# A change to a kernel

A Trainium2 kernel in Tile for eight cores. Each change is traced through the code before it is run; then its result is given, and at the end why.

## The inputs

From the reference program:

~~~python
D_MODEL = 1024
BATCH = 1
SEQ = 256
DEPTH = 4
N_MIXERS = 3
FOX_HEADS = 16
FOX_HEAD_DIM = D_MODEL // FOX_HEADS
Q_BLOCK = 128
S5_GROUP = 16
S5_GROUPS = D_MODEL // S5_GROUP
S5_STATE = 64
SCAN_CHUNK = 128
POOL_WINDOWS = (2, 4, 8, 16)
POOL_GROUP = D_MODEL // len(POOL_WINDOWS)
D_FF = ((8 * D_MODEL + 3 * 256 - 1) // (3 * 256)) * 256
DN_ALPHA = (2.0 * DEPTH) ** 0.25
DN_BETA = (8.0 * DEPTH) ** -0.25
LN_EPS = 1e-5
N_FOX = (DEPTH + 2) // 3
N_S5 = (DEPTH + 1) // 3
N_POOL = DEPTH // 3
kernel_name = "fox_s5_pool_interleaved_deepnorm"
_drawn_inputs = setup_float32
def setup_float32(seed: int = 0) -> dict:
    key = jax.random.key(0)
    ks = jax.random.split(key, 32)
    f32 = jnp.float32
    def nrm(k, shape, sc):
        return jax.random.normal(k, shape, f32) * sc
    d = D_MODEL
    a_im_base = math.pi * jnp.arange(S5_STATE, dtype=f32)
    return {
        "x": nrm(ks[0], (BATCH, SEQ, d), 1.0),
        "ln_g": 1.0 + nrm(ks[1], (DEPTH, 2, d), 0.02),
        "ln_b": nrm(ks[2], (DEPTH, 2, d), 0.02),
        "fox_w_qkv": nrm(ks[3], (N_FOX, d, 3 * d), d ** -0.5),
        "fox_w_f": nrm(ks[4], (N_FOX, d, FOX_HEADS), 0.1 * d ** -0.5),
        "fox_b_f": jax.random.uniform(ks[5], (N_FOX, FOX_HEADS), f32, 1.0, 6.0),
        "fox_w_o": nrm(ks[6], (N_FOX, d, d), DN_BETA * d ** -0.5),
        "s5_w_in": nrm(ks[7], (N_S5, d, d), d ** -0.5),
        "s5_a_re": -0.5 + nrm(ks[8], (N_S5, S5_GROUPS, S5_STATE), 0.01),
        "s5_a_im": a_im_base + nrm(ks[9], (N_S5, S5_GROUPS, S5_STATE), 0.01),
        "s5_log_dt": jax.random.uniform(ks[10], (N_S5, S5_GROUPS), f32, math.log(1e-3), math.log(1e-1)),
        "s5_b_re": nrm(ks[11], (N_S5, S5_GROUPS, S5_STATE, S5_GROUP), (2 * S5_GROUP) ** -0.5),
        "s5_b_im": nrm(ks[12], (N_S5, S5_GROUPS, S5_STATE, S5_GROUP), (2 * S5_GROUP) ** -0.5),
        "s5_c_re": nrm(ks[13], (N_S5, S5_GROUPS, S5_GROUP, S5_STATE), S5_STATE ** -0.5),
        "s5_c_im": nrm(ks[14], (N_S5, S5_GROUPS, S5_GROUP, S5_STATE), S5_STATE ** -0.5),
        "s5_d": nrm(ks[15], (N_S5, d), 1.0),
        "s5_w_glu": nrm(ks[16], (N_S5, d, 2 * d), DN_BETA * d ** -0.5),
        "s5_b_glu": nrm(ks[17], (N_S5, 2 * d), 0.02),
        "pool_w_in": nrm(ks[18], (N_POOL, d, d), d ** -0.5),
        "pool_w_grp": nrm(ks[19], (N_POOL, len(POOL_WINDOWS), POOL_GROUP, POOL_GROUP), POOL_GROUP ** -0.5),
        "pool_scale": 1.0 + nrm(ks[20], (N_POOL, d), 0.02),
        "pool_w_out": nrm(ks[21], (N_POOL, d, d), DN_BETA * d ** -0.5),
        "ffn_w1": nrm(ks[22], (DEPTH, d, D_FF), d ** -0.5),
        "ffn_w3": nrm(ks[23], (DEPTH, d, D_FF), d ** -0.5),
        "ffn_w2": nrm(ks[24], (DEPTH, D_FF, d), DN_BETA * D_FF ** -0.5),
    }
def setup_float32(seed=0):
    import zlib
    import numpy as np
    out = dict(_drawn_inputs(seed))
    spreads = {}
    factors = {'fox_w_f': 37.087,
     's5_a_re': 64.0,
     's5_a_im': 64.0,
     's5_log_dt': 64.0,
     's5_b_re': 64.0,
     's5_b_im': 64.0,
     's5_c_re': 64.0,
     's5_c_im': 64.0,
     's5_b_glu': 28.294,
     'pool_scale': 76.324}
    for name, (base, spread) in spreads.items():
        noise = np.random.default_rng([zlib.crc32(name.encode()), seed]).standard_normal(out[name].shape)
        drawn = base * np.exp(spread * noise) if base else spread * noise
        out[name] = __import__('jax').numpy.asarray(drawn.astype(out[name].dtype))
    for name, factor in factors.items():
        out[name] = (out[name] * factor).astype(out[name].dtype)
    return out
def setup_inputs():
    return {k: jnp.asarray(v).astype(jnp.bfloat16) for k, v in setup_float32(0).items()}
~~~

## The kernel

This version passes the check below. Parts that the changes do not touch are left out, as marked.

~~~python
import math
import numpy as np
from concourse import bass, mybir
BF = mybir.dt.bfloat16
F32 = mybir.dt.float32
AF = mybir.ActivationFunctionType
ALU = mybir.AluOpType
AX = mybir.AxisListType
ALPHA = 8.0 ** 0.25
EPS = 1e-5
NEG = -1e30
def input_shard_spec():
    a = ("core_a", "core_b", "hbm")
    return {
        "ln_g": (None, None, a),
        "ln_b": (None, None, a),
        "fox_w_f": (None, None, a),
        "fox_b_f": (None, a),
        "fox_w_o": (None, None, a),
        "s5_w_in": (None, None, a),
        "s5_a_re": (None, a, None),
        "s5_a_im": (None, a, None),
# ... lines 23 to 33 left out
    }
def _band_tables():
    t = np.arange(256)
    out = np.zeros((4, 256, 256), np.float32)
    for g in range(4):
        w = 2 << g
        s = t[:, None]
        tt = t[None, :]
        inside = (s <= tt) & (s > tt - w)
        out[g] = inside / np.minimum(tt + 1, w) - (s == tt)
    return out
def kernel(tc, ins, outs):
    nc = tc.nc
    G = [list(range(8))]
    x = ins["x"]
    MT = [(0, 128), (128, 128), (256, 96)]
# ... lines 50 to 57 left out
    band_dram = nc.inline_tensor(_band_tables().astype(bf))
# ... lines 59 to 61 left out
    mg_dram = nc.inline_tensor(m2.reshape(128, 128))
    kk_dram = nc.inline_tensor(np.broadcast_to(np.arange(65, dtype=np.float32), (128, 65)).copy())
    pid = nc.partition_id()
    with tc.sbuf_pool(name="w", bufs=1) as wp, tc.sbuf_pool(name="t", bufs=2) as tp, tc.psum_pool(name="ps", bufs=1) as pp:
        cnt = [0]
        def psum(tag, bufs, shape=(128, 512), dt=F32):
            cnt[0] += 1
            return pp.tile(list(shape), dt, name=f"ps{tag}{cnt[0]}", tag=tag, bufs=bufs)
        def pA():
            return psum("A", 3)
        def pB():
            return psum("B", 2)
        def pC():
            return psum("C", 2)
        def pT():
            return psum("D", 1, (128, 1024), BF)
        def tmp(shape, dt, tag, bufs=2):
            cnt[0] += 1
            return tp.tile(list(shape), dt, name=f"{tag}{cnt[0]}", tag=tag, bufs=bufs)
        def wt(shape, dt, name):
            return wp.tile(list(shape), dt, name=name)
        cst = wt([128, 512], BF, "cst")
        nc.sync.dma_start(out=cst[:], in_=cdram[:, :])
        ident, ntri, nones, maskneg = (cst[:, 128 * i : 128 * i + 128] for i in range(4))
        xs = tmp([128, 2, 1024], BF, "big", 1)
        nc.sync.dma_start(out=xs[:], in_=x[0].rearrange("(h p) d -> p h d", p=128))
        wq, wf, bfr, wo = [], [], [], []
        for i in range(2):
            wq.append(wt([128, 8, 3, 128], BF, f"wq{i}"))
            wf.append(wt([128, 8, 2], BF, f"wf{i}"))
            bfr.append(wt([128, 2], BF, f"bfr{i}"))
            wo.append(wt([128, 8, 128], BF, f"wo{i}"))
        def load_fox(i):
            for q in range(3):
                nc.sync.dma_start(
                    out=wq[i][:, :, q, :],
                    in_=ins["fox_w_qkv"][i].rearrange("(p j) c -> p j c", j=8)[:, :, bass.ds(pid * 128 + q * 1024, 128)],
                )
            nc.sync.dma_start(out=wf[i][:], in_=ins["fox_w_f"][i].rearrange("(p j) c -> p j c", j=8))
            nc.sync.dma_start(out=bfr[i][:], in_=ins["fox_b_f"][i : i + 1].partition_broadcast(128) if False else ins["fox_b_f"][i : i + 1, :].broadcast_to([128, 2]))
            nc.sync.dma_start(out=wo[i][:], in_=ins["fox_w_o"][i].rearrange("(p j) c -> p j c", j=8))
        w1 = [wt([128, 8, 352], BF, f"w1_{i}") for i in range(4)]
        w3 = [wt([128, 8, 352], BF, f"w3_{i}") for i in range(4)]
        w2 = [wt([128, 3, 1024], BF, f"w2_{i}") for i in range(4)]
        def load_ffn(i):
            nc.sync.dma_start(out=w1[i][:], in_=ins["ffn_w1"][i].rearrange("(p j) c -> p j c", j=8))
            nc.sync.dma_start(out=w3[i][:], in_=ins["ffn_w3"][i].rearrange("(p j) c -> p j c", j=8))
            nc.sync.dma_start(out=w2[i][:, 0:2, :], in_=ins["ffn_w2"][i][0:256, :].rearrange("(k p) c -> p k c", p=128))
            nc.sync.dma_start(out=w2[i][0:96, 2, :], in_=ins["ffn_w2"][i][256:352, :])
        load_fox(0)
        xo = wt([128, 2, 128], BF, "xo")
        nc.sync.dma_start(out=xo[:], in_=x[0].rearrange("(h p) d -> p h d", p=128)[:, :, bass.ds(pid * 128, 128)])
        gbrow = wt([128, 2, 8, 128], BF, "gbrow")
        nc.sync.dma_start(out=gbrow[:, 0, :, :], in_=ins["ln_g"][:, :, :].rearrange("l s d -> (l s) d").rearrange("(o a) d -> o a d", o=1).broadcast_to([128, 8, 128]))
        nc.sync.dma_start(out=gbrow[:, 1, :, :], in_=ins["ln_b"][:, :, :].rearrange("l s d -> (l s) d").rearrange("(o a) d -> o a d", o=1).broadcast_to([128, 8, 128]))
        gb16 = wt([16, 128], BF, "gb16")
        nc.sync.dma_start(out=gb16[0:8, :], in_=ins["ln_g"][:, :, :].rearrange("l s d -> (l s) d"))
        nc.sync.dma_start(out=gb16[8:16, :], in_=ins["ln_b"][:, :, :].rearrange("l s d -> (l s) d"))
        load_ffn(0)
        win5 = wt([128, 8, 128], BF, "win5")
        nc.sync.dma_start(out=win5[:], in_=ins["s5_w_in"][0].rearrange("(p j) c -> p j c", j=8))
        par = {}
        for nm in ("s5_a_re", "s5_a_im"):
            par[nm] = wt([128, 4], BF, nm)
            nc.sync.dma_start(out=par[nm][:], in_=ins[nm][0].rearrange("(gp g2) p -> (g2 p) gp", g2=2))
        par["dt"] = wt([128, 4], BF, "logdt")
        for g2 in range(2):
            nc.sync.dma_start(
                out=par["dt"][64 * g2 : 64 * g2 + 64, :],
                in_=ins["s5_log_dt"][0:1, :].rearrange("o (gp g2) -> o g2 gp", g2=2)[:, g2, :].broadcast_to([64, 4]),
            )
        for nm in ("s5_b_re", "s5_b_im"):
            par[nm] = wt([128, 4, 16], BF, nm)
            nc.sync.dma_start(out=par[nm][:], in_=ins[nm][0].rearrange("(gp g2) p c -> (g2 p) gp c", g2=2))
        for nm in ("s5_c_re", "s5_c_im"):
            par[nm] = wt([128, 2, 64], BF, nm)
            for g2 in range(2):
                nc.sync.dma_start(out=par[nm][:, g2, :], in_=ins[nm][0].rearrange("g c p -> (g c) p"))
        dsk = wt([128, 1], BF, "dsk")
        nc.sync.dma_start(out=dsk[:], in_=ins["s5_d"][0:1, :].rearrange("o d -> d o"))
        mgm = wt([128, 128], F32, "mgm")
        nc.sync.dma_start(out=mgm[:], in_=mg_dram[:, :])
        kk = wt([128, 65], F32, "kk")
        nc.sync.dma_start(out=kk[:], in_=kk_dram[:, :])
        wglu = wt([128, 8, 2, 128], BF, "wglu")
        bglu = wt([128, 2, 128], BF, "bglu")
        for q in range(2):
            nc.sync.dma_start(
                out=wglu[:, :, q, :],
                in_=ins["s5_w_glu"][0].rearrange("(p j) c -> p j c", j=8)[:, :, bass.ds(pid * 128 + q * 1024, 128)],
            )
            nc.sync.dma_start(out=bglu[:, q, :], in_=ins["s5_b_glu"][0:1, bass.ds(pid * 128 + q * 1024, 128)].broadcast_to([128, 128]))
        load_ffn(1)
        winp = wt([128, 8, 128], BF, "winp")
        nc.sync.dma_start(out=winp[:], in_=ins["pool_w_in"][0].rearrange("(p j) c -> p j c", j=8))
        band = wt([128, 2, 256], BF, "band")
        nc.sync.dma_start(out=band[:], in_=band_dram[bass.ds(pid // 2, 1), :, :].rearrange("o (k p) t -> p (o k) t", p=128))
        wgrp = tmp([128, 4, 2, 256], BF, "big", 1)
        nc.sync.dma_start(out=wgrp[:], in_=ins["pool_w_grp"][0].rearrange("g (k p) d -> p g k d", p=128))
        wout = wt([128, 8, 128], BF, "wout")
        nc.sync.dma_start(out=wout[:], in_=ins["pool_w_out"][0].rearrange("(k p) c -> p k c", p=128))
        psc = wt([128, 8], BF, "psc")
        nc.sync.dma_start(out=psc[:], in_=ins["pool_scale"][0].rearrange("(k p) -> p k", p=128))
        load_ffn(2)
        load_fox(1)
        load_ffn(3)
        ah = [None, None]
        x0 = [wt([128, 8, 128], BF, f"x0_{h}") for h in range(2)]
        for h in range(2):
            tt = pT()
            for k in range(8):
                nc.tensor.transpose(tt[:, k * 128 : k * 128 + 128], xs[:, h, k::8], ident)
# ... lines 174 to 177 left out
        negh = wt([128, 1], F32, "negh")
        nc.vector.memset(negh[:], -0.5)
        gbcol = wt([128, 16], F32, "gbcol")
        t_ = pT()
        nc.tensor.transpose(t_[:, 0:16], gb16[:, :], ident[0:16, 0:16])
        nc.vector.tensor_copy(gbcol[:], t_[:, 0:16])
        def pack(name, n):
            return [[wt([128, 8, 128], BF, f"{name}{i}_{h}") for h in range(2)] for i in range(n)]
        hT = pack("hT", 4) * 2
        ex = pack("ex", 2) * 2
        rc = pack("rc", 2) * 2
        sr = [[wt([128, 8, 2], F32, f"sr{i}_{h}") for h in range(2)] for i in range(8)]
# ... lines 190 to 193 left out
        PJ = "R (a j) f -> S (R a) j f"
        NAT = "R p f -> S p R f"
        def gather(dst, src, pat):
            sem = cc.sems[nsem[0]]
            nsem[0] += 1
            kw = {"sizes": {"j": 8}} if "j" in pat else {}
            inc = cc.remote_dma_broadcast_einops(dst[:], src[:], remote_sem=sem, repeat=pat, **kw)
            cc.wait_inc(sem, inc, acquire=[dst[:]])
        def alltoall(dst, src):
            sem = cc.sems[nsem[0]]
            nsem[0] += 1
            inc = cc.remote_dma_broadcast_einops(dst[:], src[:], remote_sem=sem, rearrange="R p S f -> S p R f")
            cc.wait_inc(sem, inc, acquire=[dst[:]])
        def ln(st, h, zps):
            zsb = tmp([128, 128], F32, "zsb", 3)
            sq = tmp([128, 128], F32, "sq", 1)
            s2 = tmp([128, 2], F32, "s2", 3)
            nc.vector.scalar_tensor_tensor(out=zsb[:], in0=zps, scalar=1.0, in1=ah[h][:], op0=ALU.mult, op1=ALU.add, accum_out=s2[:, 0:1])
            nc.scalar.activation(out=sq[:], in_=zsb[:], func=AF.Square, accum_out=s2[:, 1:2])
            gather(sr[st][h], s2, NAT)
            sm = tmp([128, 2], F32, "sm", 3)
            mu = tmp([128, 4], F32, "mu", 3)
            nc.vector.tensor_reduce(out=sm[:], in_=sr[st][h][:].rearrange("p r k -> p k r"), axis=AX.X, op=ALU.add)
            nc.vector.tensor_scalar(out=mu[:, 0:1], in0=sm[:, 0:1], scalar1=1.0 / 1024, scalar2=None, op0=ALU.mult)
            nc.vector.scalar_tensor_tensor(out=mu[:, 1:2], in0=mu[:, 0:1], scalar=1.0, in1=mu[:, 0:1], op0=ALU.mult, op1=ALU.mult)
            nc.vector.scalar_tensor_tensor(out=mu[:, 2:3], in0=sm[:, 1:2], scalar=1.0 / 1024, in1=mu[:, 1:2], op0=ALU.mult, op1=ALU.subtract)
            nc.vector.tensor_scalar(out=mu[:, 2:3], in0=mu[:, 2:3], scalar1=EPS, scalar2=None, op0=ALU.add)
            nc.gpsimd.tensor_tensor(out=mu[:, 3:4], in0=mu[:, 2:3], in1=negh[:], op=ALU.pow)
            zh = tmp([128, 128], BF, "zh", 3)
            nc.vector.tensor_scalar(out=zh[:], in0=zsb[:], scalar1=mu[:, 0:1], scalar2=mu[:, 3:4], op0=ALU.subtract, op1=ALU.mult)
            t1 = tmp([128, 128], F32, "t1", 2)
            if st == 7:
                nc.vector.tensor_tensor(out=t1[:], in0=zh[:], in1=gbrow[:, 0, st, :], op=ALU.mult)
                ho = tmp([128, 128], BF, "ho", 2)
                nc.vector.tensor_tensor(out=ho[:], in0=t1[:], in1=gbrow[:, 1, st, :], op=ALU.add)
                gather(hT[st][h], ho, NAT)
                nc.sync.dma_start(out=outs[0][0][h * 128 : h * 128 + 128, :], in_=hT[st][h][:].rearrange("p r f -> p (r f)"))
                return
            tt = pT()
            nc.tensor.transpose(tt[:, 0:128], zh[:], ident)
            hs = tmp([128, 128], BF, "hs", 3)
            nc.scalar.activation(out=hs[:], in_=tt[:, 0:128], func=AF.Identity, scale=gbcol[:, st : st + 1], bias=gbcol[:, 8 + st : 9 + st])
            gather(hT[st][h], hs, PJ)
            nc.vector.tensor_tensor(out=t1[:], in0=zh[:], in1=gbrow[:, 0, st, :], op=ALU.mult)
            nc.vector.tensor_tensor(out=t1[:], in0=t1[:], in1=gbrow[:, 1, st, :], op=ALU.add)
            a_ = tmp([128, 128], F32, f"ah{h}", 2)
            nc.vector.tensor_scalar(out=a_[:], in0=t1[:], scalar1=ALPHA, scalar2=None, op0=ALU.mult)
            ah[h] = a_
        def ffn(i, h):
            hin = hT[2 * i][h]
            hid = tmp([128, 3, 128], BF, "hid", 2)
            for m, (m0, mn) in enumerate(MT):
                ps = pA()
                for k in range(8):
                    nc.tensor.matmul(ps[0:mn, 0:128], lhsT=w1[i][:, k, m0 : m0 + mn], rhs=hin[:, k, :], start=k == 0, stop=k == 7)
                for k in range(8):
                    nc.tensor.matmul(ps[0:mn, 128:256], lhsT=w3[i][:, k, m0 : m0 + mn], rhs=hin[:, k, :], start=k == 0, stop=k == 7)
                s = tmp([128, 128], F32, "silu", 3)
                nc.scalar.activation(out=s[0:mn, :], in_=ps[0:mn, 0:128], func=AF.Silu)
                nc.vector.tensor_tensor(out=hid[0:mn, m, :], in0=s[0:mn, :], in1=ps[0:mn, 128:256], op=ALU.mult)
            y = tmp([128, 8, 128], BF, "y", 2)
            for n in range(2):
                ps = pB()
                for k, (m0, mn) in enumerate(MT):
                    nc.tensor.matmul(ps[:], lhsT=hid[0:mn, k, :], rhs=w2[i][0:mn, k, n * 512 : n * 512 + 512], start=k == 0, stop=k == 2)
                dst = y[:, n * 4 : n * 4 + 4, :].rearrange("p s f -> p (s f)")
                if n == 0:
                    nc.scalar.copy(out=dst, in_=ps[:])
                else:
                    nc.vector.tensor_copy(dst, ps[:])
            alltoall(rc[i][h], y)
            zp = pC()
            for r in range(8):
                nc.tensor.matmul(zp[:, 0:128], lhsT=ident, rhs=rc[i][h][:, r, :], start=r == 0, stop=r == 7)
            ln(2 * i + 1, h, zp[:, 0:128])
        fk, fv, fl = {}, {}, {}
        def fox(i, layer, h, hin):
# ... lines 271 to 310 left out
            for e in range(2):
                S = pA()
# ... lines 313 to 320 left out
                P = tmp([128, 256], BF, "P", 3)
# ... lines 322 to 327 left out
                PT = tmp([128, 256], BF, "PT", 3)
# ... lines 329 to 335 left out
            for e in range(2):
                for b in range(h + 1):
                    nc.tensor.matmul(po[:, 0:128], lhsT=fv[i][b][:, e, :], rhs=pe[e][:, b * 128 : b * 128 + 128], start=n == 0, stop=n == tot - 1)
                    n += 1
            o = tmp([128, 128], BF, "osb", 2)
            nc.vector.tensor_copy(o[:], po[:, 0:128])
            gather(ex[layer][h], o, PJ)
            zp = pC()
            for k in range(8):
                nc.tensor.matmul(zp[:, 0:128], lhsT=ex[layer][h][:, k, :], rhs=wo[i][:, k, :], start=k == 0, stop=k == 7)
            ln(2 * layer, h, zp[:, 0:128])
        TWO_PI = 2 * math.pi
        MAGIC = 12582912.0
        def s5_params():
            V = nc.vector
            P4 = lambda n: wt([128, 4], F32, n)
            are, aim, dt = P4("are"), P4("aim"), P4("dtt")
            V.tensor_copy(are[:], par["s5_a_re"][:])
# ... lines 354 to 358 left out
            nc.scalar.activation(out=mag[:], in_=ard[:], func=AF.Exp)
            def reduce_angle(dst, src, shift, scratch):
                V.tensor_scalar(out=dst, in0=src, scalar1=shift, scalar2=None, op0=ALU.add)
                V.tensor_scalar(out=scratch, in0=dst, scalar1=1.0 / TWO_PI, scalar2=MAGIC, op0=ALU.mult, op1=ALU.add)
                V.tensor_scalar(out=scratch, in0=scratch, scalar1=-MAGIC, scalar2=None, op0=ALU.add)
                V.scalar_tensor_tensor(out=dst, in0=scratch, scalar=-6.28125, in1=dst, op0=ALU.mult, op1=ALU.add)
                V.scalar_tensor_tensor(out=dst, in0=scratch, scalar=-(TWO_PI - 6.28125), in1=dst, op0=ALU.mult, op1=ALU.add)
                V.tensor_scalar(out=dst, in0=dst, scalar1=3.141592, scalar2=-3.141592, op0=ALU.min, op1=ALU.max)
# ... lines 367 to 409 left out
            bb = lambda t: t[:].rearrange("p (g o) -> p g o", o=1).broadcast_to([128, 4, 16])
            def cmul(outr, outi, sr_, si_, xr, xi, u1):
                V.tensor_tensor(out=outr, in0=xr, in1=bb(sr_), op=ALU.mult)
                V.tensor_tensor(out=u1, in0=xi, in1=bb(si_), op=ALU.mult)
                V.tensor_tensor(out=outr, in0=outr, in1=u1, op=ALU.subtract)
                V.tensor_tensor(out=outi, in0=xi, in1=bb(sr_), op=ALU.mult)
                V.tensor_tensor(out=u1, in0=xr, in1=bb(si_), op=ALU.mult)
                V.tensor_tensor(out=outi, in0=outi, in1=u1, op=ALU.add)
            BL = wt([128, 4, 2, 4, 16], F32, "BL")
# ... lines 419 to 423 left out
            BD = wt([128, 4, 2, 128], BF, "BD")
# ... lines 425 to 432 left out
            BT = wt([128, 4, 2, 128], BF, "BT")
# ... lines 434 to 438 left out
            CR = wt([128, 2, 128], F32, "CR")
# ... lines 440 to 444 left out
            KA = wt([128, 5, 2, 128], BF, "KA")
# ... lines 446 to 463 left out
            KL = wt([128, 4, 128], BF, "KL")
# ... lines 465 to 474 left out
            df = wt([128, 1], F32, "df")
            V.tensor_copy(df[:], dsk[:])
            V.scalar_tensor_tensor(out=KL[:, 0, :], in0=ident, scalar=df[:], in1=KL[:, 0, :], op0=ALU.mult, op1=ALU.add)
            up = wt([128, 4, 4, 64], BF, "s5up")
            nc.gpsimd.memset(up[:], 0.0)
            return dict(ang=ang, scr=scr, up=up, M4=M4, sinT=sinT, cosT=cosT, BT=BT, KA=KA, KL=KL)
        def s5():
            V = nc.vector
            layer = 1
            u = wt([128, 4, 64], BF, "s5u")
            up = s5p["up"]
            for h in range(2):
                ps = pA()
                for k in range(8):
                    nc.tensor.matmul(ps[:, 0:128], lhsT=win5[:, k, :], rhs=hT[1][h][:, k, :], start=k == 0, stop=k == 7)
                V.tensor_copy(u[:, :, 32 * h : 32 * h + 32], ps[:, 0:128].rearrange("p (n s) -> p s n", s=4))
                for gp in range(4):
                    sl = slice(32 * gp, 32 * gp + 32)
                    dst, src = up[sl, :, gp, 32 * h : 32 * h + 32], ps[sl, 0:128].rearrange("p (n s) -> p s n", s=4)
                    if gp % 2:
                        V.tensor_copy(dst, src)
                    else:
                        nc.scalar.copy(out=dst, in_=src)
            X = [pA(), pA()]
            for r in range(2):
                for s in range(4):
                    nc.tensor.matmul(X[r][:, 0:256], lhsT=s5p["BT"][:, 3 - s, r, :], rhs=up[:, s, :, :].rearrange("p g n -> p (g n)"), start=s == 0, stop=s == 3)
            cosT, sinT = s5p["cosT"], s5p["sinT"]
            c1, s1 = cosT[:, :, 1:65], sinT[:, :, 1:65]
            c0, s0 = cosT[:, :, 0:64], sinT[:, :, 0:64]
# ... lines 505 to 523 left out
            E = [wt([128, 4, 64], BF, f"E{r}") for r in range(2)]
# ... lines 525 to 530 left out
            Y = pA()
            for t in range(4):
                for s in range(t + 1):
                    nc.tensor.matmul(Y[:, t * 64 : t * 64 + 64], lhsT=s5p["KL"][:, t - s, :], rhs=u[:, s, :], start=s == 0, stop=False, skip_group_check=True)
                for gp in range(4):
                    sl = slice(32 * gp, 32 * gp + 32)
                    for r in range(2):
                        nc.tensor.matmul(Y[sl, t * 64 : t * 64 + 64], lhsT=s5p["KA"][:, t + 1, r, sl], rhs=E[r][:, gp, :], start=False, stop=r == 1, tile_position=(0, 32 * gp), skip_group_check=True)
            for h in range(2):
                ge = tmp([128, 128], BF, "ge", 2)
                nc.scalar.activation(
                    out=ge[:].rearrange("p (n s) -> p s n", s=4),
                    in_=Y[:, 0:256].rearrange("p (s n) -> p s n", s=4)[:, :, 32 * h : 32 * h + 32],
                    func=AF.Gelu_apprx_tanh,
                )
                gather(ex[layer][h], ge, PJ)
                pg = pB()
                for k in range(8):
                    nc.tensor.matmul(pg[:, 0:256], lhsT=ex[layer][h][:, k, :], rhs=wglu[:, k, :, :].rearrange("p a b -> p (a b)"), start=k == 0, stop=k == 7)
                vg = tmp([128, 256], F32, "vg", 2)
                V.tensor_tensor(out=vg[:], in0=pg[:, 0:256], in1=bglu[:].rearrange("p a b -> p (a b)"), op=ALU.add)
                sg = tmp([128, 128], F32, "sg", 2)
                nc.scalar.activation(out=sg[:], in_=vg[:, 128:256], func=AF.Tanh, scale=0.5)
                V.scalar_tensor_tensor(out=sg[:], in0=sg[:], scalar=1.0, in1=vg[:, 0:128], op0=ALU.add, op1=ALU.mult)
                V.tensor_scalar(out=sg[:], in0=sg[:], scalar1=0.5, scalar2=None, op0=ALU.mult)
                ln(2 * layer, h, sg[:])
        def pool_params():
            V = nc.vector
            pscf = wt([128, 8], F32, "pscf")
            V.tensor_copy(pscf[:], psc[:])
            wos = wt([128, 8, 128], BF, "wos")
            for k in range(8):
                V.tensor_scalar(out=wos[:, k, :], in0=wout[:, k, :], scalar1=pscf[:, k : k + 1], scalar2=None, op0=ALU.mult)
            weff = wt([128, 8, 128], BF, "weff")
            for g in range(4):
                wT = tmp([128, 2, 2, 128], BF, "wgT", 2)
                tt = pT()
                for kc in range(2):
                    for kd in range(2):
                        nc.tensor.transpose(tt[:, (kd * 2 + kc) * 128 : (kd * 2 + kc) * 128 + 128], wgrp[:, g, kc, kd * 128 : kd * 128 + 128], ident)
                nc.scalar.copy(out=wT[:].rearrange("p a b c -> p (a b c)"), in_=tt[:, 0:512])
                pw = pC()
                for kc in range(2):
                    for kd in range(2):
                        nc.tensor.matmul(pw[:, kc * 128 : kc * 128 + 128], lhsT=wT[:, kd, kc, :], rhs=wos[:, g * 2 + kd, :], start=kd == 0, stop=kd == 1)
                V.tensor_copy(weff[:, 2 * g : 2 * g + 2, :].rearrange("p a b -> p (a b)"), pw[:, 0:256])
            return weff
        pu = [wt([128, 128], BF, f"pu{h}") for h in range(2)]
        def pool(h):
            layer = 2
            ps = pA()
            for k in range(8):
                nc.tensor.matmul(ps[:, 0:128], lhsT=hT[3][h][:, k, :], rhs=winp[:, k, :], start=k == 0, stop=k == 7)
            nc.vector.tensor_copy(pu[h][:], ps[:, 0:128])
            pm = pA()
            for b in range(h + 1):
                nc.tensor.matmul(pm[:, 0:128], lhsT=pu[b][:], rhs=band[:, b, h * 128 : h * 128 + 128], start=b == 0, stop=b == h)
            m = tmp([128, 128], BF, "pm", 2)
            nc.scalar.copy(out=m[:], in_=pm[:, 0:128])
            gather(ex[layer][h], m, NAT)
            zp = pC()
            for k in range(8):
                nc.tensor.matmul(zp[:, 0:128], lhsT=ex[layer][h][:, k, :], rhs=weff[:, k, :], start=k == 0, stop=k == 7)
            ln(2 * layer, h, zp[:, 0:128])
        for h in range(2):
            fox(0, 0, h, x0[h])
        s5p = s5_params()
        for h in range(2):
            ffn(0, h)
        s5()
        weff = pool_params()
        for h in range(2):
            ffn(1, h)
        for h in range(2):
            pool(h)
        for h in range(2):
            ffn(2, h)
        for h in range(2):
            fox(1, 3, h, hT[5][h])
        for h in range(2):
            ffn(3, h)
        cc_cm.__exit__(None, None, None)
~~~

## The check

Each version is built for the chip and then run in the instruction-level simulator with its race detector on. The run must end, and the outputs must be finite and agree with the reference within bounds. A version can fail by a data race, a semaphore race, a deadlock, NaN or inf, wrong values, a read of memory that it has not written, or a refusal by the build. The simulator fills memory that was never written with NaN and refuses most reads of bytes that still belong to an earlier tile. Tile gives a tile its slot at its first write; tiles of one tag take their slots in the order in which the code first writes them, while other ready work may be reordered; a deadlock over slots is found when the kernel is built. The race detector takes semaphore waits and drains, with what follows from them, as order. Queue order serves between TensorE's matmuls and transposes, except in the row-tile case below; on another engine it does not order a compute instruction's write after an earlier compute instruction's read, whatever the distance. It also counts as data races, when nothing orders them, two engines on one PSUM bank and 32-partition quadrant, reads included; two matmuls from different row tiles of one tiling mode into one bank and quadrant; and two Pool instructions in which different Q7 cores both read or both write the same 16 partitions, the cores being counted from each operand's start partition. A wait on an engine's compute instruction covers its earlier compute instructions. Most reads of SBUF or PSUM bytes last written under another tensor's name are refused, padding included.

## Change 1, to the kernel above

~~~diff
--- before.py
+++ after.py
@@ -91,80 +91,95 @@
             wf.append(wt([128, 8, 2], BF, f"wf{i}"))
             bfr.append(wt([128, 2], BF, f"bfr{i}"))
             wo.append(wt([128, 8, 128], BF, f"wo{i}"))
-        def load_fox(i):
+        loads = []
+        def now(out, in_):
+            return nc.sync.dma_start(out=out, in_=in_)
+        def later(out, in_):
+            loads.append(lambda: nc.sync.dma_start(out=out, in_=in_))
+        def load_fox(i, D):
             for q in range(3):
-                nc.sync.dma_start(
-                    out=wq[i][:, :, q, :],
-                    in_=ins["fox_w_qkv"][i].rearrange("(p j) c -> p j c", j=8)[:, :, bass.ds(pid * 128 + q * 1024, 128)],
+                D(
+                    wq[i][:, :, q, :],
+                    ins["fox_w_qkv"][i].rearrange("(p j) c -> p j c", j=8)[:, :, bass.ds(pid * 128 + q * 1024, 128)],
                 )
-            nc.sync.dma_start(out=wf[i][:], in_=ins["fox_w_f"][i].rearrange("(p j) c -> p j c", j=8))
-            nc.sync.dma_start(out=bfr[i][:], in_=ins["fox_b_f"][i : i + 1].partition_broadcast(128) if False else ins["fox_b_f"][i : i + 1, :].broadcast_to([128, 2]))
-            nc.sync.dma_start(out=wo[i][:], in_=ins["fox_w_o"][i].rearrange("(p j) c -> p j c", j=8))
+            D(wf[i][:], ins["fox_w_f"][i].rearrange("(p j) c -> p j c", j=8))
+            D(bfr[i][:], ins["fox_b_f"][i : i + 1, :].broadcast_to([128, 2]))
+            D(wo[i][:], ins["fox_w_o"][i].rearrange("(p j) c -> p j c", j=8))
         w1 = [wt([128, 8, 352], BF, f"w1_{i}") for i in range(4)]
         w3 = [wt([128, 8, 352], BF, f"w3_{i}") for i in range(4)]
         w2 = [wt([128, 3, 1024], BF, f"w2_{i}") for i in range(4)]
-        def load_ffn(i):
-            nc.sync.dma_start(out=w1[i][:], in_=ins["ffn_w1"][i].rearrange("(p j) c -> p j c", j=8))
-            nc.sync.dma_start(out=w3[i][:], in_=ins["ffn_w3"][i].rearrange("(p j) c -> p j c", j=8))
-            nc.sync.dma_start(out=w2[i][:, 0:2, :], in_=ins["ffn_w2"][i][0:256, :].rearrange("(k p) c -> p k c", p=128))
-            nc.sync.dma_start(out=w2[i][0:96, 2, :], in_=ins["ffn_w2"][i][256:352, :])
-        load_fox(0)
+        def load_up(i, D):
+            for w, nm in ((w1, "ffn_w1"), (w3, "ffn_w3")):
+                v = ins[nm][i].rearrange("(p j) c -> p j c", j=8)
+                for q in range(2):
+                    D(w[i][:, 4 * q : 4 * q + 4, :], v[:, 4 * q : 4 * q + 4, :])
+        def load_dn(i, D):
+            for k in range(2):
+                D(w2[i][:, k, :], ins["ffn_w2"][i][128 * k : 128 * k + 128, :])
+            D(w2[i][0:96, 2, :], ins["ffn_w2"][i][256:352, :])
+        load_fox(0, now)
         xo = wt([128, 2, 128], BF, "xo")
-        nc.sync.dma_start(out=xo[:], in_=x[0].rearrange("(h p) d -> p h d", p=128)[:, :, bass.ds(pid * 128, 128)])
+        now(xo[:], x[0].rearrange("(h p) d -> p h d", p=128)[:, :, bass.ds(pid * 128, 128)])
         gbrow = wt([128, 2, 8, 128], BF, "gbrow")
-        nc.sync.dma_start(out=gbrow[:, 0, :, :], in_=ins["ln_g"][:, :, :].rearrange("l s d -> (l s) d").rearrange("(o a) d -> o a d", o=1).broadcast_to([128, 8, 128]))
-        nc.sync.dma_start(out=gbrow[:, 1, :, :], in_=ins["ln_b"][:, :, :].rearrange("l s d -> (l s) d").rearrange("(o a) d -> o a d", o=1).broadcast_to([128, 8, 128]))
         gb16 = wt([16, 128], BF, "gb16")
-        nc.sync.dma_start(out=gb16[0:8, :], in_=ins["ln_g"][:, :, :].rearrange("l s d -> (l s) d"))
-        nc.sync.dma_start(out=gb16[8:16, :], in_=ins["ln_b"][:, :, :].rearrange("l s d -> (l s) d"))
-        load_ffn(0)
-        win5 = wt([128, 8, 128], BF, "win5")
-        nc.sync.dma_start(out=win5[:], in_=ins["s5_w_in"][0].rearrange("(p j) c -> p j c", j=8))
+        for q, nm in enumerate(("ln_g", "ln_b")):
+            v = ins[nm][:, :, :].rearrange("l s d -> (l s) d")
+            now(gb16[8 * q : 8 * q + 8, :], v)
+        load_up(0, now)
+        for q, nm in enumerate(("ln_g", "ln_b")):
+            v = ins[nm][:, :, :].rearrange("l s d -> (l s) d")
+            now(gbrow[:, q, :, :], v.rearrange("(o a) d -> o a d", o=1).broadcast_to([128, 8, 128]))
+        load_dn(0, now)
         par = {}
         for nm in ("s5_a_re", "s5_a_im"):
             par[nm] = wt([128, 4], BF, nm)
-            nc.sync.dma_start(out=par[nm][:], in_=ins[nm][0].rearrange("(gp g2) p -> (g2 p) gp", g2=2))
+            now(par[nm][:], ins[nm][0].rearrange("(gp g2) p -> (g2 p) gp", g2=2))
         par["dt"] = wt([128, 4], BF, "logdt")
         for g2 in range(2):
-            nc.sync.dma_start(
-                out=par["dt"][64 * g2 : 64 * g2 + 64, :],
-                in_=ins["s5_log_dt"][0:1, :].rearrange("o (gp g2) -> o g2 gp", g2=2)[:, g2, :].broadcast_to([64, 4]),
+            now(
+                par["dt"][64 * g2 : 64 * g2 + 64, :],
+                ins["s5_log_dt"][0:1, :].rearrange("o (gp g2) -> o g2 gp", g2=2)[:, g2, :].broadcast_to([64, 4]),
             )
         for nm in ("s5_b_re", "s5_b_im"):
             par[nm] = wt([128, 4, 16], BF, nm)
-            nc.sync.dma_start(out=par[nm][:], in_=ins[nm][0].rearrange("(gp g2) p c -> (g2 p) gp c", g2=2))
+            now(par[nm][:], ins[nm][0].rearrange("(gp g2) p c -> (g2 p) gp c", g2=2))
         for nm in ("s5_c_re", "s5_c_im"):
             par[nm] = wt([128, 2, 64], BF, nm)
             for g2 in range(2):
-                nc.sync.dma_start(out=par[nm][:, g2, :], in_=ins[nm][0].rearrange("g c p -> (g c) p"))
+                now(par[nm][:, g2, :], ins[nm][0].rearrange("g c p -> (g c) p"))
         dsk = wt([128, 1], BF, "dsk")
-        nc.sync.dma_start(out=dsk[:], in_=ins["s5_d"][0:1, :].rearrange("o d -> d o"))
+        now(dsk[:], ins["s5_d"][0:1, :].rearrange("o d -> d o"))
         mgm = wt([128, 128], F32, "mgm")
-        nc.sync.dma_start(out=mgm[:], in_=mg_dram[:, :])
+        now(mgm[:], mg_dram[:, :])
         kk = wt([128, 65], F32, "kk")
-        nc.sync.dma_start(out=kk[:], in_=kk_dram[:, :])
+        now(kk[:], kk_dram[:, :])
+        win5 = wt([128, 8, 128], BF, "win5")
+        later(win5[:], ins["s5_w_in"][0].rearrange("(p j) c -> p j c", j=8))
         wglu = wt([128, 8, 2, 128], BF, "wglu")
         bglu = wt([128, 2, 128], BF, "bglu")
         for q in range(2):
-            nc.sync.dma_start(
-                out=wglu[:, :, q, :],
-                in_=ins["s5_w_glu"][0].rearrange("(p j) c -> p j c", j=8)[:, :, bass.ds(pid * 128 + q * 1024, 128)],
+            later(
+                wglu[:, :, q, :],
+                ins["s5_w_glu"][0].rearrange("(p j) c -> p j c", j=8)[:, :, bass.ds(pid * 128 + q * 1024, 128)],
             )
-            nc.sync.dma_start(out=bglu[:, q, :], in_=ins["s5_b_glu"][0:1, bass.ds(pid * 128 + q * 1024, 128)].broadcast_to([128, 128]))
-        load_ffn(1)
+            later(bglu[:, q, :], ins["s5_b_glu"][0:1, bass.ds(pid * 128 + q * 1024, 128)].broadcast_to([128, 128]))
+        load_up(1, later)
+        load_dn(1, later)
+        wgrp = tmp([128, 4, 2, 256], BF, "big", 1)
+        later(wgrp[:], ins["pool_w_grp"][0].rearrange("g (k p) d -> p g k d", p=128))
+        wout = wt([128, 8, 128], BF, "wout")
+        later(wout[:], ins["pool_w_out"][0].rearrange("(k p) c -> p k c", p=128))
+        psc = wt([128, 8], BF, "psc")
+        later(psc[:], ins["pool_scale"][0].rearrange("(k p) -> p k", p=128))
         winp = wt([128, 8, 128], BF, "winp")
-        nc.sync.dma_start(out=winp[:], in_=ins["pool_w_in"][0].rearrange("(p j) c -> p j c", j=8))
+        later(winp[:], ins["pool_w_in"][0].rearrange("(p j) c -> p j c", j=8))
         band = wt([128, 2, 256], BF, "band")
-        nc.sync.dma_start(out=band[:], in_=band_dram[bass.ds(pid // 2, 1), :, :].rearrange("o (k p) t -> p (o k) t", p=128))
-        wgrp = tmp([128, 4, 2, 256], BF, "big", 1)
-        nc.sync.dma_start(out=wgrp[:], in_=ins["pool_w_grp"][0].rearrange("g (k p) d -> p g k d", p=128))
-        wout = wt([128, 8, 128], BF, "wout")
-        nc.sync.dma_start(out=wout[:], in_=ins["pool_w_out"][0].rearrange("(k p) c -> p k c", p=128))
-        psc = wt([128, 8], BF, "psc")
-        nc.sync.dma_start(out=psc[:], in_=ins["pool_scale"][0].rearrange("(k p) -> p k", p=128))
-        load_ffn(2)
-        load_fox(1)
-        load_ffn(3)
+        later(band[:], band_dram[bass.ds(pid // 2, 1), :, :].rearrange("o (k p) t -> p (o k) t", p=128))
+        load_up(2, later)
+        load_dn(2, later)
+        load_fox(1, later)
+        load_up(3, later)
+        load_dn(3, later)
         ah = [None, None]
         x0 = [wt([128, 8, 128], BF, f"x0_{h}") for h in range(2)]
         for h in range(2):
@@ -193,52 +208,67 @@
         nsem = [0]
         PJ = "R (a j) f -> S (R a) j f"
         NAT = "R p f -> S p R f"
-        def gather(dst, src, pat):
+        def pump(gate, n=1):
+            for _ in range(n):
+                if loads:
+                    d = loads.pop(0)()
+                    tc.add_manual_dep(d.ins, gate.ins.name, mybir.DependencyInfo(mybir.DependencyClass.Sync, mybir.DependencyReason.DATA), reason="load after send")
+        extra = []
+        def gather(dst, src, pat, gate=None):
             sem = cc.sems[nsem[0]]
             nsem[0] += 1
             kw = {"sizes": {"j": 8}} if "j" in pat else {}
             inc = cc.remote_dma_broadcast_einops(dst[:], src[:], remote_sem=sem, repeat=pat, **kw)
             cc.wait_inc(sem, inc, acquire=[dst[:]])
-        def alltoall(dst, src):
+            if gate is not None:
+                pump(gate)
+        def alltoall(dst, src, gate):
             sem = cc.sems[nsem[0]]
             nsem[0] += 1
             inc = cc.remote_dma_broadcast_einops(dst[:], src[:], remote_sem=sem, rearrange="R p S f -> S p R f")
             cc.wait_inc(sem, inc, acquire=[dst[:]])
+            pump(gate)
         def ln(st, h, zps):
-            zsb = tmp([128, 128], F32, "zsb", 3)
-            sq = tmp([128, 128], F32, "sq", 1)
-            s2 = tmp([128, 2], F32, "s2", 3)
-            nc.vector.scalar_tensor_tensor(out=zsb[:], in0=zps, scalar=1.0, in1=ah[h][:], op0=ALU.mult, op1=ALU.add, accum_out=s2[:, 0:1])
-            nc.scalar.activation(out=sq[:], in_=zsb[:], func=AF.Square, accum_out=s2[:, 1:2])
-            gather(sr[st][h], s2, NAT)
-            sm = tmp([128, 2], F32, "sm", 3)
-            mu = tmp([128, 4], F32, "mu", 3)
-            nc.vector.tensor_reduce(out=sm[:], in_=sr[st][h][:].rearrange("p r k -> p k r"), axis=AX.X, op=ALU.add)
-            nc.vector.tensor_scalar(out=mu[:, 0:1], in0=sm[:, 0:1], scalar1=1.0 / 1024, scalar2=None, op0=ALU.mult)
-            nc.vector.scalar_tensor_tensor(out=mu[:, 1:2], in0=mu[:, 0:1], scalar=1.0, in1=mu[:, 0:1], op0=ALU.mult, op1=ALU.mult)
-            nc.vector.scalar_tensor_tensor(out=mu[:, 2:3], in0=sm[:, 1:2], scalar=1.0 / 1024, in1=mu[:, 1:2], op0=ALU.mult, op1=ALU.subtract)
-            nc.vector.tensor_scalar(out=mu[:, 2:3], in0=mu[:, 2:3], scalar1=EPS, scalar2=None, op0=ALU.add)
-            nc.gpsimd.tensor_tensor(out=mu[:, 3:4], in0=mu[:, 2:3], in1=negh[:], op=ALU.pow)
-            zh = tmp([128, 128], BF, "zh", 3)
-            nc.vector.tensor_scalar(out=zh[:], in0=zsb[:], scalar1=mu[:, 0:1], scalar2=mu[:, 3:4], op0=ALU.subtract, op1=ALU.mult)
+            with tc.high_priority():
+                zsb = tmp([128, 128], F32, "zsb", 3)
+                sq = tmp([128, 128], F32, "sq", 1)
+                s2 = tmp([128, 2], F32, "s2", 3)
+                nc.vector.scalar_tensor_tensor(out=zsb[:], in0=zps, scalar=1.0, in1=ah[h][:], op0=ALU.mult, op1=ALU.add, accum_out=s2[:, 0:1])
+                gate = nc.scalar.activation(out=sq[:], in_=zsb[:], func=AF.Square, scale=1.0 / 32, accum_out=s2[:, 1:2])
+            gather(sr[st][h], s2, NAT, gate)
+            yield
+            with tc.high_priority():
+                sm = tmp([128, 2], F32, "sm", 3)
+                mu = tmp([128, 4], F32, "mu", 3)
+                nc.vector.tensor_reduce(out=sm[:], in_=sr[st][h][:].rearrange("p r k -> p k r"), axis=AX.X, op=ALU.add)
+                nc.vector.scalar_tensor_tensor(out=mu[:, 1:2], in0=sm[:, 0:1], scalar=2.0**-20, in1=sm[:, 0:1], op0=ALU.mult, op1=ALU.mult)
+                nc.vector.scalar_tensor_tensor(out=mu[:, 2:3], in0=sm[:, 1:2], scalar=EPS, in1=mu[:, 1:2], op0=ALU.add, op1=ALU.subtract)
+                nc.gpsimd.tensor_tensor(out=mu[:, 3:4], in0=mu[:, 2:3], in1=negh[:], op=ALU.pow)
+                nc.vector.tensor_scalar(out=mu[:, 0:1], in0=sm[:, 0:1], scalar1=1.0 / 1024, scalar2=None, op0=ALU.mult)
+                zh = tmp([128, 128], BF, "zh", 3)
+                nc.vector.tensor_scalar(out=zh[:], in0=zsb[:], scalar1=mu[:, 0:1], scalar2=mu[:, 3:4], op0=ALU.subtract, op1=ALU.mult)
+                if st < 7:
+                    tt = pT()
+                    nc.tensor.transpose(tt[:, 0:128], zh[:], ident)
+                    hs = tmp([128, 128], BF, "hs", 3)
+                    gate = nc.scalar.activation(out=hs[:], in_=tt[:, 0:128], func=AF.Identity, scale=gbcol[:, st : st + 1], bias=gbcol[:, 8 + st : 9 + st])
             t1 = tmp([128, 128], F32, "t1", 2)
             if st == 7:
-                nc.vector.tensor_tensor(out=t1[:], in0=zh[:], in1=gbrow[:, 0, st, :], op=ALU.mult)
-                ho = tmp([128, 128], BF, "ho", 2)
-                nc.vector.tensor_tensor(out=ho[:], in0=t1[:], in1=gbrow[:, 1, st, :], op=ALU.add)
+                with tc.high_priority():
+                    nc.vector.tensor_tensor(out=t1[:], in0=zh[:], in1=gbrow[:, 0, st, :], op=ALU.mult)
+                    ho = tmp([128, 128], BF, "ho", 2)
+                    nc.vector.tensor_tensor(out=ho[:], in0=t1[:], in1=gbrow[:, 1, st, :], op=ALU.add)
                 gather(hT[st][h], ho, NAT)
                 nc.sync.dma_start(out=outs[0][0][h * 128 : h * 128 + 128, :], in_=hT[st][h][:].rearrange("p r f -> p (r f)"))
+                yield
                 return
-            tt = pT()
-            nc.tensor.transpose(tt[:, 0:128], zh[:], ident)
-            hs = tmp([128, 128], BF, "hs", 3)
-            nc.scalar.activation(out=hs[:], in_=tt[:, 0:128], func=AF.Identity, scale=gbcol[:, st : st + 1], bias=gbcol[:, 8 + st : 9 + st])
-            gather(hT[st][h], hs, PJ)
+            gather(hT[st][h], hs, PJ, gate)
             nc.vector.tensor_tensor(out=t1[:], in0=zh[:], in1=gbrow[:, 0, st, :], op=ALU.mult)
             nc.vector.tensor_tensor(out=t1[:], in0=t1[:], in1=gbrow[:, 1, st, :], op=ALU.add)
             a_ = tmp([128, 128], F32, f"ah{h}", 2)
             nc.vector.tensor_scalar(out=a_[:], in0=t1[:], scalar1=ALPHA, scalar2=None, op0=ALU.mult)
             ah[h] = a_
+            yield
         def ffn(i, h):
             hin = hT[2 * i][h]
             hid = tmp([128, 3, 128], BF, "hid", 2)
@@ -260,12 +290,13 @@
                 if n == 0:
                     nc.scalar.copy(out=dst, in_=ps[:])
                 else:
-                    nc.vector.tensor_copy(dst, ps[:])
-            alltoall(rc[i][h], y)
+                    gate = nc.vector.tensor_copy(dst, ps[:])
+            alltoall(rc[i][h], y, gate)
+            yield
             zp = pC()
             for r in range(8):
                 nc.tensor.matmul(zp[:, 0:128], lhsT=ident, rhs=rc[i][h][:, r, :], start=r == 0, stop=r == 7)
-            ln(2 * i + 1, h, zp[:, 0:128])
+            yield from ln(2 * i + 1, h, zp[:, 0:128])
         fk, fv, fl = {}, {}, {}
         def fox(i, layer, h, hin):
             q0 = h * 128
@@ -338,12 +369,13 @@
                     nc.tensor.matmul(po[:, 0:128], lhsT=fv[i][b][:, e, :], rhs=pe[e][:, b * 128 : b * 128 + 128], start=n == 0, stop=n == tot - 1)
                     n += 1
             o = tmp([128, 128], BF, "osb", 2)
-            nc.vector.tensor_copy(o[:], po[:, 0:128])
-            gather(ex[layer][h], o, PJ)
+            gate = nc.vector.tensor_copy(o[:], po[:, 0:128])
+            gather(ex[layer][h], o, PJ, gate)
+            yield
             zp = pC()
             for k in range(8):
                 nc.tensor.matmul(zp[:, 0:128], lhsT=ex[layer][h][:, k, :], rhs=wo[i][:, k, :], start=k == 0, stop=k == 7)
-            ln(2 * layer, h, zp[:, 0:128])
+            yield from ln(2 * layer, h, zp[:, 0:128])
         TWO_PI = 2 * math.pi
         MAGIC = 12582912.0
         def s5_params():
@@ -478,23 +510,27 @@
             up = wt([128, 4, 4, 64], BF, "s5up")
             nc.gpsimd.memset(up[:], 0.0)
             return dict(ang=ang, scr=scr, up=up, M4=M4, sinT=sinT, cosT=cosT, BT=BT, KA=KA, KL=KL)
-        def s5():
+        s5u = {}
+        def s5_in(h):
+            V = nc.vector
+            if h == 0:
+                s5u["u"] = wt([128, 4, 64], BF, "s5u")
+            u, up = s5u["u"], s5p["up"]
+            ps = pA()
+            for k in range(8):
+                nc.tensor.matmul(ps[:, 0:128], lhsT=win5[:, k, :], rhs=hT[1][h][:, k, :], start=k == 0, stop=k == 7)
+            V.tensor_copy(u[:, :, 32 * h : 32 * h + 32], ps[:, 0:128].rearrange("p (n s) -> p s n", s=4))
+            for gp in range(4):
+                sl = slice(32 * gp, 32 * gp + 32)
+                dst, src = up[sl, :, gp, 32 * h : 32 * h + 32], ps[sl, 0:128].rearrange("p (n s) -> p s n", s=4)
+                if gp % 2:
+                    V.tensor_copy(dst, src)
+                else:
+                    nc.scalar.copy(out=dst, in_=src)
+        def s5_core():
             V = nc.vector
             layer = 1
-            u = wt([128, 4, 64], BF, "s5u")
-            up = s5p["up"]
-            for h in range(2):
-                ps = pA()
-                for k in range(8):
-                    nc.tensor.matmul(ps[:, 0:128], lhsT=win5[:, k, :], rhs=hT[1][h][:, k, :], start=k == 0, stop=k == 7)
-                V.tensor_copy(u[:, :, 32 * h : 32 * h + 32], ps[:, 0:128].rearrange("p (n s) -> p s n", s=4))
-                for gp in range(4):
-                    sl = slice(32 * gp, 32 * gp + 32)
-                    dst, src = up[sl, :, gp, 32 * h : 32 * h + 32], ps[sl, 0:128].rearrange("p (n s) -> p s n", s=4)
-                    if gp % 2:
-                        V.tensor_copy(dst, src)
-                    else:
-                        nc.scalar.copy(out=dst, in_=src)
+            u, up = s5u["u"], s5p["up"]
             X = [pA(), pA()]
             for r in range(2):
                 for s in range(4):
@@ -538,22 +574,29 @@
                         nc.tensor.matmul(Y[sl, t * 64 : t * 64 + 64], lhsT=s5p["KA"][:, t + 1, r, sl], rhs=E[r][:, gp, :], start=False, stop=r == 1, tile_position=(0, 32 * gp), skip_group_check=True)
             for h in range(2):
                 ge = tmp([128, 128], BF, "ge", 2)
-                nc.scalar.activation(
+                gate = nc.scalar.activation(
                     out=ge[:].rearrange("p (n s) -> p s n", s=4),
                     in_=Y[:, 0:256].rearrange("p (s n) -> p s n", s=4)[:, :, 32 * h : 32 * h + 32],
                     func=AF.Gelu_apprx_tanh,
                 )
-                gather(ex[layer][h], ge, PJ)
-                pg = pB()
-                for k in range(8):
-                    nc.tensor.matmul(pg[:, 0:256], lhsT=ex[layer][h][:, k, :], rhs=wglu[:, k, :, :].rearrange("p a b -> p (a b)"), start=k == 0, stop=k == 7)
-                vg = tmp([128, 256], F32, "vg", 2)
-                V.tensor_tensor(out=vg[:], in0=pg[:, 0:256], in1=bglu[:].rearrange("p a b -> p (a b)"), op=ALU.add)
-                sg = tmp([128, 128], F32, "sg", 2)
-                nc.scalar.activation(out=sg[:], in_=vg[:, 128:256], func=AF.Tanh, scale=0.5)
-                V.scalar_tensor_tensor(out=sg[:], in0=sg[:], scalar=1.0, in1=vg[:, 0:128], op0=ALU.add, op1=ALU.mult)
-                V.tensor_scalar(out=sg[:], in0=sg[:], scalar1=0.5, scalar2=None, op0=ALU.mult)
-                ln(2 * layer, h, sg[:])
+                gather(ex[layer][h], ge, PJ, gate)
+        def s5(h):
+            V = nc.vector
+            layer = 1
+            s5_in(h)
+            if h == 1:
+                s5_core()
+            yield
+            pg = pB()
+            for k in range(8):
+                nc.tensor.matmul(pg[:, 0:256], lhsT=ex[layer][h][:, k, :], rhs=wglu[:, k, :, :].rearrange("p a b -> p (a b)"), start=k == 0, stop=k == 7)
+            vg = tmp([128, 256], F32, "vg", 2)
+            V.tensor_tensor(out=vg[:], in0=pg[:, 0:256], in1=bglu[:].rearrange("p a b -> p (a b)"), op=ALU.add)
+            sg = tmp([128, 128], F32, "sg", 2)
+            nc.scalar.activation(out=sg[:], in_=vg[:, 128:256], func=AF.Tanh, scale=0.5)
+            V.scalar_tensor_tensor(out=sg[:], in0=sg[:], scalar=1.0, in1=vg[:, 0:128], op0=ALU.add, op1=ALU.mult)
+            V.tensor_scalar(out=sg[:], in0=sg[:], scalar1=0.5, scalar2=None, op0=ALU.mult)
+            yield from ln(2 * layer, h, sg[:])
         def pool_params():
             V = nc.vector
             pscf = wt([128, 8], F32, "pscf")
@@ -586,27 +629,42 @@
             for b in range(h + 1):
                 nc.tensor.matmul(pm[:, 0:128], lhsT=pu[b][:], rhs=band[:, b, h * 128 : h * 128 + 128], start=b == 0, stop=b == h)
             m = tmp([128, 128], BF, "pm", 2)
-            nc.scalar.copy(out=m[:], in_=pm[:, 0:128])
-            gather(ex[layer][h], m, NAT)
+            gate = nc.scalar.copy(out=m[:], in_=pm[:, 0:128])
+            gather(ex[layer][h], m, NAT, gate)
+            yield
             zp = pC()
             for k in range(8):
                 nc.tensor.matmul(zp[:, 0:128], lhsT=ex[layer][h][:, k, :], rhs=weff[:, k, :], start=k == 0, stop=k == 7)
-            ln(2 * layer, h, zp[:, 0:128])
-        for h in range(2):
-            fox(0, 0, h, x0[h])
-        s5p = s5_params()
-        for h in range(2):
-            ffn(0, h)
-        s5()
-        weff = pool_params()
-        for h in range(2):
-            ffn(1, h)
-        for h in range(2):
-            pool(h)
-        for h in range(2):
-            ffn(2, h)
-        for h in range(2):
-            fox(1, 3, h, hT[5][h])
-        for h in range(2):
-            ffn(3, h)
+            yield from ln(2 * layer, h, zp[:, 0:128])
+        s5box = {}
+        def chain(h):
+            yield from fox(0, 0, h, x0[h])
+            yield from ffn(0, h)
+            yield from s5(h)
+            yield from ffn(1, h)
+            yield from pool(h)
+            yield from ffn(2, h)
+            yield from fox(1, 3, h, hT[5][h])
+            yield from ffn(3, h)
+        order = ["A"] * 3 + ["B"] * 2
+        for i in range(4):
+            order += list("ABAABABABABB") if i < 3 else list("ABAAB")
+        chains = {"A": chain(0), "B": chain(1)}
+        left = {"A": 24, "B": 24}
+        with tc.manual_schedule(engines={mybir.EngineType.Pool}):
+            done = 0
+            for c in order + ["A", "B"] * 24:
+                if left[c] == 0:
+                    continue
+                next(chains[c])
+                left[c] -= 1
+                done += 1
+                if done == 5:
+                    s5p = s5_params()
+                if done == 20:
+                    weff = pool_params()
+            for c in chains.values():
+                assert next(c, None) is None
+        while loads:
+            loads.pop(0)()
         cc_cm.__exit__(None, None, None)
~~~

### Trace

1. Diff, hunk by hunk.
 - Loads: `now` issues a DMA at once; `later` appends a closure to `loads`. FFN loads are split into `load_up` and `load_dn`; `win5`, `wglu`, `bglu`, the pool weights, FFN 1 to 3 and fox 1 are deferred. `wgrp` still shares tag "big" (bufs 1) with `xs`.
 - `gather`/`alltoall`: an optional `gate`, and `pump`, which issues one deferred load with a manual dependency.
 - `ln`: a generator with two yields; `Square` gets `scale=1.0 / 32`; the variance arithmetic is shortened; `high_priority` blocks are added.
 - `ffn`, `fox`, `pool`: one yield after their exchange, then `yield from ln`.
 - `s5`: split into `s5_in(h)`, `s5_core()` (X, E, Y, both `ge` gathers) and `s5(h)`.
 - Driver: two chains, `order`, 24 steps each, `s5_params` at done 5, `pool_params` at done 20, Pool scheduled manually.

2. Step counts. Each sublayer yields once after its exchange and twice in `ln`, so 8 sublayers give 24 yields, matching `left = {"A": 24, "B": 24}`. The closing `next(c, None) is None` resumes each chain after its last yield and finishes it. The `st == 7` path has `yield` before `return`, so the count holds there too.

3. Layer-norm arithmetic. The Square output is (z/32)², so `sm[:, 1:2]` is the sum of z² over 1024. `mu[:, 1:2]` is sum² · 2^-20, the mean squared. `mu[:, 2:3]` is (E[z²] + EPS) − mean². Then Pool raises it to -0.5. The result equals the old formula, and `mu[:, 0:1]` is written before the `zh` line reads it. The `sm`, `mu` and `negh` operands are SBUF fp32 columns on the engines used before. No value fault here.

4. Do the deferred loads come before their readers in the trace? The list is: 0 win5; 1 to 4 wglu and bglu; 5 to 11 FFN 1; 12 wgrp; 13 wout; 14 psc; 15 winp; 16 band; 17 to 23 FFN 2; 24 to 29 fox 1; 30 to 36 FFN 3. The driver starts A1 A2 A3 B1 B2, which pump loads 0 to 4. Then "ABAABABABABB" gives A4 B3 A5 A6 B4 A7 B5 A8 B6 A9 B7 B8, steps 6 to 17. Steps 6 to 10 pump 5 to 9. A7 is `s5(0)` up to its yield and contains only `s5_in(0)`, hence no pump. B5 pumps 10, A8 pumps 11, B6 pumps 12, A9 pumps 13, B7 (two gathers) pumps 14 and 15, B8 pumps 16. `win5` is read at A7 after load 0; `wglu` at A8 after loads 1 to 4; FFN 1 at A10 (step 18) after load 11; `wgrp`, `wout` and `psc` at done 20 after load 14. These early readers are all in time.

5. Does "big" deadlock? Its first write is `xs`, whose printed readers are the opening transposes; `wgrp` is first written by load 12 at step 14, and `pool_params` reads it later. Nothing `xs` needs depends on `wgrp`. The question closes on those transposes standing before the driver.

6. `s5p` at A7: step 11, while `if done == 5: s5p = s5_params()` ran earlier. `up` is memset there, and `s5u["u"]` is created in `s5_in(0)`. Both names exist. For `s5_params` itself, left-out lines are unchanged and not guessed at.

7. Who writes `ex[1][0]` before A8 reads it? A8 is the second step of `s5(0)`: A1 to A3 are fox, A4 to A6 are ffn(0), A7 to A9 are s5. It starts right after the `yield` with
 `nc.tensor.matmul(pg[:, 0:256], lhsT=ex[layer][h][:, k, :], rhs=wglu[:, k, :, :]...`
 for layer 1, h 0. The only printed write to that tile by this point in the layers is `gather(ex[layer][h], ge, PJ, gate)` inside `s5_core`. `s5_core` is called under `if h == 1:`, that is, in the first step of `s5(1)`, which is B7.

8. Position of B7. Chain B's fox is B1 to B3, its ffn(0) B4 to B6, its s5 B7 to B9. Written out: step 11 A7, 12 B5, 13 A8, 14 B6, 15 A9, 16 B7. A8 is step 13, three steps before B7. `next(chains[c])` runs plain Python, so A8's eight matmuls are traced before either `ge` gather exists.

9. Could an earlier write cover the read? `ex = pack("ex", 2) * 2`, so `ex[0]` and `ex[2]` are one tile pair and `ex[1]` and `ex[3]` the other. Before step 13 only `gather(ex[layer][h], o, PJ, gate)` of fox layer 0 ran, which fills `ex[0]`. Layer 3 is far ahead at A19. `ex[1][0]` therefore has no data at A8. The setup lines 190 to 193 are partly left out; nothing printed there fills it.

10. Could the scheduler repair this by reordering? Dependencies come from tile accesses in program order. At A8 there is no earlier gather into `ex[1][0]`, so no wait on the gather's semaphore; B7's gather becomes a write after that read. The operand comes from bytes never written, NaN in the simulator, on every schedule. Should the tile's first write trouble slot assignment instead, the build would stop; the printed lines do not settle that.

11. Does the same reversal occur elsewhere? In `pool(1)`, `pu[0]` is needed, and `pool(0)`'s first step A13 precedes B13; fox 1's first step A19 likewise precedes B19. The first fox has A1 before B1. Only s5 makes chain A depend on chain B, and there the order list is backward for h 0. For h 1, B8 follows B7, so its read is covered.

12. Remaining places. The w1/w3 halves `4 * q : 4 * q + 4` with q 0, 1 cover 8 chunks; w2's rows 0 to 127, 128 to 255 and 256 to 351 cover 352. Each exchange still takes its own semaphore through `nsem`, and the number of exchanges is unchanged. `add_manual_dep` is given the load and the gate's name; its direction is not settled by the printed lines.

13. Weighing. The fault at step 13 is certain on every schedule: the GLU matmuls of the first half read `ex[1][0]` before its first filling exchange is issued. NaN spreading to the output and a refusal at the build are consequences or alternatives, but the first event is an unwritten read. The manual dependency direction is only a possibility and ranks below. The forecast is a failure by reading memory that was never written.

Verdict before the run: it reads memory that it has not written, or goes out of bounds (chance of passing: 4 in 100).

### Result

The version read memory that it had not written, or went out of bounds.

~~~text
concourse.bass_interp.WorkerFailure: Worker process crashed during simulation: 1 (exit code 1), 2 (exit code 1), 3 (exit code 1), 4 (exit code 1), 5 (exit code 1), 6 (exit code 1), 7 (exit code 1), 8 (exit code 1)
Worker 1 raised RuntimeError: Attempt to read data for sbuf tensor ex1_0_232 (id: 65) accessed memory that's uninitialized
(The other workers' errors are in this exception's `raised`, and on stderr.)
~~~

## Trying a fix

Steps 7 to 10 found this: `ex1_0` is `ex[1][0]`, read at A8 before B7's gather; 232 and 65 only label the tensor. A repair can put B7 ahead of A8. `order` is where: moving `s5_core` to A7 would lack half 1.

~~~diff
--- before.py
+++ after.py
@@ -649,5 +649,5 @@
         order = ["A"] * 3 + ["B"] * 2
         for i in range(4):
-            order += list("ABAABABABABB") if i < 3 else list("ABAAB")
+            order += list(("ABAABABBBABA", "ABAABABABABB", "ABAABABABABB", "ABAAB")[i])
         chains = {"A": chain(0), "B": chain(1)}
         left = {"A": 24, "B": 24}
~~~

The first round becomes A4 B3 A5 A6 B4 A7 B5 B6 B7 A8 B8 A9, so the gather precedes its reader and later rounds start as before. Loads 11 to 14 change gates but load 14 still issues at step 15, before `pool_params`; `zsb` never holds more than two live tiles. The remaining risk is a fault hidden behind the first, in the manual dependencies, the priorities or left-out lines; a pass is likelier. Chance of passing: 80 in 100.

The patched version passed the check.

The run confirms that issuing B7 before A8 cures the fault; the patched version was not run on a chip. No gather, wait or barrier is added. It moves A8 from step 13 to 15 and A9 from step 15 to 17. Their places ahead of B7 are ones that the data never allowed, but A9 did not have to follow B8 as well. "Loads 11 to 14 change gates" is too narrow: loads 11 to 16 do, load 15 moving from B7 to B8 and load 16 from B8 to A9. The word "still" fits only load 14's place before `pool_params`: in change 1 it was issued at step 16, not 15. The direction of the manual dependency remains unproven.

## Why change 1 failed

The rule is a settled one of the tools: `cc.wait_inc(..., acquire=[dst[:]])` holds later accesses of `dst`, not earlier ones, so nothing delays a read issued before it. In the original, `gather(ex[layer][h], ge, PJ)` precedes the matmuls in the same pass of the loop in `s5()`. By the code a chip would be harmed: the matmuls would take whatever SBUF held before the exchanged data.

The trace in hindsight. Steps 7 and 8 decided it, and the positions that they give hold. These details elsewhere are wrong, and neither changes the forecast. Step 1 calls the gate optional for `alltoall` too, whose signature requires it. Step 2 says that each sublayer yields once after its exchange, but the first `yield` of `s5(0)` follows no exchange of its own, as steps 4 and 7 show; the count of 24 still holds.

Step 10 left open whether the build would stop over the tile's first write; the version built, and the read was refused in simulation. Step 9 leaned on left-out lines 190 to 193, and the message confirms that nothing there fills the tile. Step 12 left the direction of `add_manual_dep` open; the patched version keeps those lines, so they did not fail this check. The shortened variance and the deferred loads, closed in steps 3 and 4, also stand in the patched version.

To carry over. When straight-line code is split into interleaved generators, write out the order list and check, for each tile filled by one chain and read by another, that the filling step is issued before the reading step.
